# Encoder layer with windowed and differential attention and Winograd-form feed-forward

A Trainium2 kernel in Tile, and a series of changes to it. Each change is traced through the code, then its result is given.

The kernel splits float32 operands into high and low float32r halves and builds most products from three TensorE matmuls in `mm3`. Attention and its gates go through the `Plan` object; normalisation, output projection and the first feed-forward columns go through two generators in `mid.run`. The remaining feed-forward columns run in a loop in which `prep` makes operands for seven half-size products per column, and ACT and DVE drain the PSUM tiles `X2` and `ZW`. The last matrix product walks `steps`: phases 1, 2, 5, 6, 3, 7, 4 form a seven-product scheme over quadrants, with plain remainder columns as `s1` and `s0`, and `prep_to` prepares operands a few steps ahead. Tile orders the engines by data dependencies and slot releases, and in places `tc.manual_schedule` fixes the order of DVE, ACT and SP to that of the code.

## The inputs

The reference program's inputs, by name, type and shape:

~~~text
x: float32 [1, 512, 1024]
meta_tokens: float32 [16, 1024]
pre_mix_gain: float32 [1, 1024]
w_in: float32 [1, 1024, 6656]
b_gate: float32 [1, 2048]
attn_sink: float32 [1, 16]
lambda_q1: float32 [1, 64]
lambda_k1: float32 [1, 64]
lambda_q2: float32 [1, 64]
lambda_k2: float32 [1, 64]
diff_subln_gain: float32 [1, 128]
w_branch_swa: float32 [1, 1024, 1024]
w_branch_diff: float32 [1, 1024, 1024]
w_out: float32 [1, 1024, 1024]
post_mix_gain: float32 [1, 1024]
pre_ffn_gain: float32 [1, 1024]
w_ffn_in: float32 [1, 1024, 5632]
w_ffn_out: float32 [1, 2816, 1024]
post_ffn_gain: float32 [1, 1024]
~~~

## The kernel

This version passes the check below. Parts that the changes do not touch are left out, as marked.

~~~python
from contextlib import ExitStack
import numpy as np
import concourse.bass as bass
import concourse.tile as tile
from concourse import mybir
F32 = mybir.dt.float32
F32R = mybir.dt.float32r
BF16 = mybir.dt.bfloat16
AF = mybir.ActivationFunctionType
ALU = mybir.AluOpType
AX = mybir.AxisListType
PSUM = bass.MemoryType.PSUM
P = 128
D = 1024
KT = D // P
NTOK = 512
NMETA = 16
EXT = NTOK + NMETA
HALF = EXT // 2
KX = EXT + NMETA
DFF = 2816
NFF = DFF // P
LAMBDA_INIT = 0.8 - 0.6 * 1.0
EPS = 1e-6
class Order:
    def __init__(self):
        self.t = 0.0
        self.flags = {}
        self.pend = []
    def flag(self, name):
        self.flags[name] = self.t
    def after(self, *names, lat=0.0):
        f = self.flags
        return lambda: max([f[n] for n in names], default=0.0) + lat if all(n in f for n in names) else None
    def later(self, delay, cost, fn):
        self.pend.append((self.t + delay, cost, fn))
# ... lines 37 to 74 left out
    def __init__(self, tag=None, mk=None):
        self.tag, self.mk, self.tile, self.slot = tag, mk, None, None
        self.users, self.writers, self.left = [], [], 0
    @property
    def t(self):
        if self.tile is None:
            self.tile = self.mk()
        return self.tile
class Task:
    def __init__(self, n, eng, cost, fn, prio, port, land):
        self.n, self.eng, self.cost, self.fn, self.prio, self.port, self.land = n, eng, cost, fn, prio, port, land
        self.deps, self.alloc, self.bufs, self.done, self.start = set(), [], [], None, None
class Plan:
    SLACK = {-1: 0.0, 0: 0.0, 1: 0.4, 2: 1.5, 3: 2.0, 4: 3.0, 5: 6.0, 6: 8.0, 7: 15.0}
    AFTER = dict(PE=0.22, ACT=0.07, DVE=0.07, POOL=0.12, SP=0.1)
    def __init__(self, tags):
        self.slots = {t: [0.0] * n for t, n in tags.items()}
        self.tasks, self.sigs, self.bufs, self.last = [], {}, [], {}
    def buf(self, tag=None, mk=None):
        b = Buf(tag, mk)
        self.bufs.append(b)
        return b
    def held(self, tag, tile):
        b = self.buf(tag)
        b.tile = tile
        b.slot = self.slots[tag].index(0.0)
        self.slots[tag][b.slot] = None
        return b
    def ready(self, b, t):
        k = Task(-1, "SP", 0.0, None, 0, False, 0.0)
        k.start = k.done = t
        b.writers.append(k)
# ... lines 107 to 133 left out
    def run(self):
# ... lines 135 to 138 left out
        while any(todo.values()):
            best = None
            for e, ks in todo.items():
# ... lines 142 to 168 left out
                if best is None or t < best[0]:
                    best = (t, k)
            assert best is not None, "tasks wait for each other: %s" % [
                (k.n, k.eng, k.fn.__qualname__, [b.tag for b in k.alloc]) for ks in todo.values() for k in ks
                if all(d.done is not None for d in k.deps)]
# ... lines 174 to 192 left out
def encoder(ctx, tc, I, out, dbg=None):
# ... lines 194 to 196 left out
    def dump(name, ap):
        if name in dbg:
            sp.dma_start(out=dbg[name], in_=ap)
    const = ctx.enter_context(tc.tile_pool(name="const", bufs=1))
    wp = ctx.enter_context(tc.tile_pool(name="wp", bufs=3))
    big = ctx.enter_context(tc.tile_pool(name="big", bufs=1))
    def sub_hi(lo, src, hi, eng=None):
        (eng or dve).tensor_tensor(out=lo, in0=src, in1=hi.bitcast(F32), op=ALU.subtract)
    def split(hi, lo, src, scale=None, eng=None):
        if scale is None:
            act.copy(out=hi, in_=src)
            sub_hi(lo, src, hi, eng)
        else:
            act.activation(out=hi, in_=src, func=AF.Copy, scale=scale)
            dve.scalar_tensor_tensor(out=lo, in0=src, scalar=scale, in1=hi.bitcast(F32),
                                     op0=ALU.mult, op1=ALU.subtract)
    nw = [0]
    def load_w(src, k=KT, dst=None):
        raw = wp.tile([P, k, D // k], F32, tag="wr", name="wr", bufs=RB)
        sp.dma_start(out=raw, in_=src.rearrange("p (k c) -> p k c", k=k))
        if dst is None:
            dst = [wp.tile([P, k, D // k], F32R, tag=t, name=t) for t in ("wh", "wl")]
# ... lines 219 to 226 left out
    def mm_t(n):
        return max(0.109, n / 2400.0 + 0.0135)
    def mm3(ps, a, b, first, last, **more):
        ah, al = a
        bh, bl = b
        pe.matmul(out=ps, lhsT=ah, rhs=bh, start=first, stop=False, **more)
        pe.matmul(out=ps, lhsT=ah, rhs=bl, start=False, stop=False, **more)
        pe.matmul(out=ps, lhsT=al, rhs=bh, start=False, stop=last, **more)
    def proj_g(ps, w, x, c0, c1):
        for k in range(KT):
            mm3(ps, (w[0][:, k, :], w[1][:, k, :]), (x[0][:, k, c0:c1], x[1][:, k, c0:c1]),
                k == 0, k == KT - 1)
            yield 3 * mm_t(c1 - c0), 0.0
    def proj(*a):
        for _ in proj_g(*a):
            pass
    def rsqrt_cols(pl, ss, n, scale, tag, extra=None, bufs=1):
        m = ss.shape[1]
        v, h, y, z = (pl.tile([P, m], F32, tag=tag + c, name=tag + c, bufs=bufs) for c in "vhyz")
# ... lines 246 to 258 left out
    ident = const.tile([P, P], F32, name="ident")
    ones = const.tile([P, P], F32R, name="ones")
    vec = const.tile([P, 8 + 16 + 16 + 3], F32, name="vec")
    hb = const.tile([P, 16], F32, name="hb")
    nsink = const.tile([P, 16], F32, name="nsink")
    g08 = const.tile([P, 1], F32, name="g08")
    nlam = const.tile([P, 1], F32, name="nlam")
    qsc = const.tile([P, 1], F32, name="qsc")
    mhalf = const.tile([P, 8], F32, name="mhalf")
    epsc = const.tile([P, 1], F32, name="epsc")
    mgain = vec[:, 0:8]
    low, sign = vec[:, 41:42], vec[:, 42:43]
    zero = const.tile([P, 256], F32, name="zero")
    NB = 8
    LAT = dict(norm=8.32)
    RB = 3
    RT = 5
# ... lines 276 to 278 left out
    zp = ctx.enter_context(tc.tile_pool(name="zp", bufs=1))
    at = tc.tile_pool(name="at", bufs=1)
    atp = at.__enter__()
    rot = atp.tile([P, 3, EXT], F32, name="rot")
    rbc = atp.tile([P, EXT], F32, name="rbc")
    ps = ctx.enter_context(tc.tile_pool(name="ps", bufs=1, space=PSUM))
    swap = tc.tile_pool(name="sa", bufs=2, space=PSUM)
    sap = swap.__enter__()
    sd = []
    def s_one():
        return sap.tile([P, 512], F32, tag="Sw", name="Sw")
    def s_two(name):
        if not sd:
            swap.__exit__(None, None, None)
            sd.append(ctx.enter_context(tc.tile_pool(name="sd", bufs=1, space=PSUM)))
        return sd[0].tile([P, 2, 512], F32, tag="S", name=name)
    def pr_t(n=512):
        t = ps.tile([P, 512], F32, tag="pr", name="pr", bufs=3)
        return t[:, 0:n]
    def tr_t():
        return ps.tile([P, 512], F32, tag="tr", name="tr", bufs=2)
    start = tc.manual_schedule(engines={mybir.EngineType.DVE, mybir.EngineType.Activation, mybir.EngineType.SP})
    start.__enter__()
    warm = atp.tile([P, P], BF16, tag="rt", name="warm", bufs=RT)
    dve.memset(warm, 0.0)
    wps = ps.tile([P, 512], F32, tag="av", name="wps")
    for _ in range(60):
        pe.matmul(out=wps[:, 0:P], lhsT=warm, rhs=warm, start=True, stop=True)
    xh = big.tile([P, KT, EXT], F32R, tag="xh", name="xh")
    xl = big.tile([P, KT, EXT], F32R, tag="xl", name="xl")
    X = (xh, xl)
    xn = big.tile([P, 4, D], F32, tag="t1", name="xn")
    xm = big.tile([NMETA, D], F32, tag="oh", name="xm")
    sp.dma_start(out=vec, in_=I["vec"])
    xr = [zp.tile([P, 2, EXT], F32, tag="kk", name="xr", bufs=4) for _ in range(4)]
    def x_load(k):
        sp.dma_start(out=xr[k // 2][:, k % 2], in_=I["xT"][k])
    def x_split(k):
        r = xr[k // 2][:, k % 2]
        act.activation(out=xh[:, k, :], in_=r, func=AF.Copy, scale=mgain[:, k:k + 1])
        dve.scalar_tensor_tensor(out=xl[:, k, :], in0=r, scalar=mgain[:, k:k + 1],
                                 in1=xh[:, k, :].bitcast(F32), op0=ALU.mult, op1=ALU.subtract)
    def w_half(w, n, h):
        if h == 0:
            w.extend([wp.tile([P, KT, P], F32, tag="wr", name="wr", bufs=RB),
                      wp.tile([P, KT, P], F32R, tag="wh", name="wh"), wp.tile([P, KT, P], F32R, tag="wl", name="wl")])
        ks = slice(h * KT // 2, (h + 1) * KT // 2)
        sp.dma_start(out=w[0][:, ks], in_=I["w_in"][n].rearrange("p (k c) -> p k c", k=KT)[:, ks])
        split(w[1][:, ks], w[2][:, ks], w[0][:, ks])
# ... lines 328 to 339 left out
    wV = load_w(I["w_in"][2], dst=[atp.tile([P, KT, P], F32R, tag="p", name="wV", bufs=2) for _ in range(2)])
# ... lines 341 to 351 left out
    onesf = atp.tile([P, P], F32, tag="rt", name="onesf", bufs=RT)
# ... lines 353 to 366 left out
    ss = const.tile([P, 5], F32, name="ss")
    pool.memset(ss, 1.0)
    for t in range(5):
        src, n = (xn[:, t], P) if t < 4 else (xm, NMETA)
        jk = atp.tile([P, D], BF16, tag="rt", name="jk", bufs=RT)
# ... lines 372 to 376 left out
    kraw = [atp.tile([P, EXT], F32, tag="q", name="kraw", bufs=8) for _ in range(2)]
# ... lines 378 to 382 left out
    rps = ps.tile([P, 512], F32, tag="av", name="rps")
    for t in range(4):
        rb = atp.tile([P, P], F32, tag="rt", name="rb", bufs=RT)
        dve.tensor_copy(out=rb, in_=rst[:, t:t + 1].broadcast_to([P, P]))
        pe.transpose(out=rps[:, t * P:(t + 1) * P], in_=rb, identity=ident)
    rb = atp.tile([P, P], F32, tag="rt", name="rb", bufs=RT)
# ... lines 389 to 395 left out
    lt = atp.tile([P, 4, 64], F32, tag="rt", name="lt", bufs=RT)
    sp.dma_start(out=lt, in_=I["lam"])
    lj = atp.tile([P, 2, 64], F32, tag="rt", name="lj", bufs=RT)
    ls = const.tile([P, 2], F32, name="ls")
# ... lines 400 to 405 left out
    bd1 = atp.tile([P, 512], F32R, tag="rt", name="bdm", bufs=RT)
    for c in range(2):
        pool.tensor_copy(out=bd1[:, c * 256:(c + 1) * 256], in_=zero)
    mk1 = atp.tile([P, 416], F32, tag="rt", name="mk1", bufs=RT)
    mk2 = atp.tile([P, 400], F32, tag="rt", name="mk2", bufs=RT)
# ... lines 411 to 416 left out
    def sb(tag, shape, dt, name, n, pool_=None):
        return buf(tag, lambda: (pool_ or atp).tile(shape, dt, tag=tag, name=name, bufs=n))
    def bank(tag, n, name):
        return buf(tag, lambda: ps.tile([P, 512], F32, tag=tag, name=name, bufs=n))
# ... lines 421 to 434 left out
    def products(w, x, xb, c0, c1, dep=()):
        wh, wl = w
        pb = bank("pr", 3, "pr")
        for k in range(KT):
            T("PE", 3 * mm_t(c1 - c0),
              lambda k=k: mm3(pb.t[:, 0:c1 - c0], (wh.t[:, k, :], wl.t[:, k, :]),
                              (x[0][:, k, c0:c1], x[1][:, k, c0:c1]), k == 0, k == KT - 1),
              r=[wh, wl] + xb, w=[pb], dep=dep, prio=20 + nfill[0])
        return pb
    def rope_t(hl, pa, pb, c0, n, p0, o0, scale, more=False):
        ta = sb("ta", [P, 2, HALF], F32, "ta", 2)
        tb = sb("tb", [P, 2, HALF], F32, "tb", 1)
        m = 2 * n / 528.0
        def half(t, src, i):
            dve.tensor_tensor(out=t.t[:, :, 0:n], in0=src.t[:, p0:p0 + n].unsqueeze(1).broadcast_to([P, 2, n]),
                              in1=rot[:, i:i + 2, c0:c0 + n], op=ALU.mult)
        def low(o, n):
            dve.scalar_tensor_tensor(out=hl.t[:, :, 1, o:o + n], in0=ta.t[:, :, 0:n], scalar=scale,
                                     in1=hl.t[:, :, 0, o:o + n].bitcast(F32), op0=ALU.mult, op1=ALU.subtract)
        def high(o, n):
            act.activation(out=hl.t[:, :, 0, o:o + n], in_=ta.t[:, :, 0:n], func=AF.Copy, scale=scale)
# ... lines 456 to 465 left out
    def move(out, in_, r, w, dep=(), land=2.7):
        return T("SP", 0.6, lambda: sp.dma_start(out=out().bitcast(F32), in_=in_().bitcast(F32)), r=r, w=w, dep=dep,
                 prio=2, land=land)
    X_ = []
    w3 = [pl.held(t, x) for t, x in zip(("wh", "wl"), wV2)]
    def v_scaled(pv):
        vt = sb("vt", [P, EXT], F32, "VT", 1)
        for h in range(2):
            cs = slice(h * HALF, (h + 1) * HALF)
            T("DVE", 0.43, lambda h=h, cs=cs: dve.tensor_tensor(out=vt.t[:, cs], in0=pv[h].t[:, 0:HALF], in1=rbc[:, cs],
                                                               op=ALU.mult), r=[pv[h]], w=[vt], prio=4)
        return vt
# ... lines 478 to 488 left out
        def blocks():
            for b in range(4):
                pe.transpose(out=tr.t[:, b * P:(b + 1) * P], in_=vt.t[:, NMETA + b * P:NMETA + (b + 1) * P],
                             identity=ident)
        T("PE", 0.44, blocks, r=[vt], w=[tr], dep=dep, prio=8)
        return tr, tm
    def split_t(hi, lo, src, r, wh_, wl_, ca=0.59, cd=0.69, prio=1, chain=None):
        T("ACT", ca, lambda: act.copy(out=hi(), in_=src()), r=r, w=[wh_], prio=prio, chain=chain)
        T("DVE", cd, lambda: sub_hi(lo(), src(), hi()), r=r + [wh_], w=[wl_], prio=prio)
    VS, VM = [], []
# ... lines 499 to 512 left out
    oh = big.tile([P, KT, NTOK], F32R, tag="oh", name="oh")
    ol = big.tile([P, KT, NTOK], F32R, tag="ol", name="ol")
    OH = [buf() for _ in range(16)]
    Sw2 = [s_one(), s_one()]
    S0 = pl.held("S", Sw2)
    aTm = atp.tile([P, 512], F32R, tag="am", name="aTm")
    for c in range(2):
        act.copy(out=aTm[:, c * 256:(c + 1) * 256], in_=zero)
    AM = buf()
    BD = [AM, pl.held("rt", bd1)]
    MK = [pl.held("rt", t) for t in (mk1, mk2)]
    PV = [pl.held("tr", t) for t in pV]
    for b in MK:
        pl.ready(b, 5.0)
    ROT = buf()
    T("DVE", 1.84, lambda: dve.tensor_tensor(out=rot, in0=rot, in1=rbc.unsqueeze(1).broadcast_to([P, 3, EXT]),
                                             op=ALU.mult), w=[ROT], prio=5)
    KB = []
    KR = [buf(None, lambda t=t: t) for t in kraw]
# ... lines 532 to 534 left out
    for g in range(4):
        K = sb("kk", [P, 2, KX], F32R, "KK", 4, zp)
# ... lines 537 to 540 left out
    BLK = [
# ... lines 542 to 546 left out
    QS, PT, HH = {}, {}, {}
    Ssteps, Ttr = {}, {}
    def small(shape, name):
        b = buf(None, lambda: atp.tile([P] + shape, F32, tag=name, name=name, bufs=4))
        return b
# ... lines 552 to 566 left out
    def s_swa(u):
# ... lines 568 to 578 left out
        for hh in range(4):
            h = 4 * g + hh
            S = buf("Sh")
            def prod(hh=hh, S=S):
                for x in range(2):
                    pe.matmul(out=Sw2[S.slot][:, 0:nk], lhsT=QS[g][hh].t[:, i * P:(i + 1) * P],
                              rhs=KB[g].t[:, x, r0:r1], start=(x == 0), stop=(x == 1))
# ... lines 586 to 601 left out
    def t_swa(u):
# ... lines 603 to 605 left out
        O = bank("av", 1, "O")
# ... lines 607 to 626 left out
            def trans(o=o, tr=tr):
                for hh in range(4):
                    pe.transpose(out=tr.t[:, hh * P:(hh + 1) * P], in_=pt.t[:, hh, o:o + P], identity=ident)
# ... lines 630 to 653 left out
    t1 = big.tile([P, KT, NTOK], F32, tag="t1", name="t1")
    tanhs = []
    def gate(j):
        pg = products(weights(I["w_in"][36 + j]), X, X_, NMETA, EXT)
        T("DVE", 0.69, lambda: dve.tensor_tensor(out=t1[:, j, :], in0=pg.t, in1=rbc[:, NMETA:EXT], op=ALU.mult),
          r=[pg], w=[T1[j]], prio=4)
        tanhs.append(T("ACT", 0.73, lambda: act.activation(out=t1[:, j, :], in_=t1[:, j, :], func=AF.Tanh, scale=0.5,
                                                           bias=hb[:, j:j + 1]), w=[T1[j]], prio=7))
    heads = {}
    def qk(h):
# ... lines 664 to 673 left out
        for c in range(2):
            K = sb("kk", [P, 2, EXT], F32R, "Kd", 4, zp)
            Q = sb("q", [P, EXT], F32R, "Qd", 8)
            for i in range(2):
                move(lambda i=i, K=K: K.t[32 * i:32 * i + 32], lambda i=i, c=c: hl.t[64 + 32 * c:96 + 32 * c, i, :, 0:EXT],
                     [hl], [K])
            move(lambda K=K: K.t[64:128], lambda K=K: K.t[0:64], [], [K], land=4.0)
            for i in range(2):
                for x in range(2):
                    b = 2 * x + i
                    hd["moved"] = move(lambda b=b, Q=Q: Q.t[32 * b:32 * b + 32, 0:NTOK],
                         lambda i=i, x=x, c=c: hl.t[32 * c:32 * c + 32, i, x, NMETA:EXT], [hl], [Q])
            hd["Q"].append(Q)
            hd["K"].append(K)
    def vd(h):
        hd = heads.setdefault(h, {})
        early = heads[h - 2]["Av"][0:1] if h >= 2 else Ssteps[6 + 8 * h][-1:]
        dep = heads[h - 2]["Av"][-3:-2] if h >= 2 else Ttr[7 + 8 * h][-1:]
        w = weights(I["w_in"][14 + 3 * h], early)
        vt = v_scaled([products(w, X, X_, s * HALF, (s + 1) * HALF, early) for s in range(2)])
        tr, tm = v_transposed(vt, dep)
        V = sb("v", [P, 2, 4, P], F32R, "Vd", 2)
# ... lines 696 to 702 left out
    def s_diff(h):
        hd = heads[h]
        Q, K = hd["Q"], hd["K"]
# ... lines 706 to 708 left out
        A = [buf() for _ in range(4)]
        nm, den, rc = (small([2, 4], n) for n in ("nm", "den", "rc"))
        hd["S"] = []
        for c in range(2):
            for i in range(4):
                S = buf("S", lambda: s_two("Sd"))
                def prod(c=c, i=i, S=S):
                    for s in range(2):
                        for x in range(2):
                            pe.matmul(out=S.t[:, s, 0:HALF], lhsT=Q[c].t[:, i * P:(i + 1) * P],
                                      rhs=K[c].t[:, x, s * HALF:(s + 1) * HALF], start=(x == 0), stop=(x == 1))
                hd["S"].append(T("PE", 0.12 + 4 * mm_t(HALF), prod, r=[Q[c], K[c]], w=[S], prio=1))
                one = slice(i, i + 1)
                p, pw, kp = ((lambda: pp[1].t), [pp[1]], []) if c else (a[i], [A[i]], [pp[0] if i == 3 else pa])
                T("DVE", 0.71, lambda S=S, c=c, one=one: dve.tensor_reduce(
# ... lines 724 to 734 left out
                else:
# ... lines 736 to 738 left out
                    T("DVE", 0.77, lambda p=p, i=i, one=one: dve.scalar_tensor_tensor(
                        out=a[i](), in0=p(), scalar=rc.t[:, 1, one], in1=a[i](), op0=ALU.mult, op1=ALU.add),
                      r=pw, w=[A[i]], keep=[pp[0] if i == 3 else pa], on=[("m", h, i)], prio=0, port=True)
        hd["a"], hd["A"], hd["keep"] = a, A, [pa, pp[0]]
    lnx, dd, results, B1 = [], [], [], []
    def t_diff(h):
        hd = heads[h]
        a, A, V, m = hd["a"], hd["A"], hd["V"], hd["m"]
        O = bank("av", 1, "Od")
        hd["Av"] = []
        for kb in range(5):
# ... lines 750 to 752 left out
            def trans(o=o, kk=kk, tr=tr):
                for i in range(4):
                    pe.transpose(out=tr.t[0:kk, i * P:(i + 1) * P], in_=a[i]()[:, o:o + kk], identity=ident)
# ... lines 756 to 764 left out
            def high(kb=kb, ah=ah):
                for x in range(2):
                    pe.matmul(out=O.t, lhsT=V.t[:, x, kb], rhs=ah.t, start=(kb == 0 and x == 0), stop=False)
            hd["Av"].append(T("PE", 2 * mm_t(512), high, r=[ah, V], w=[O], prio=0))
            hd["Av"].append(T("PE", mm_t(512), lambda kb=kb, al=al: pe.matmul(
# ... lines 770 to 777 left out
        def sums():
            pe.matmul(out=mp.t, lhsT=ones, rhs=sh.t, start=True, stop=False)
            pe.matmul(out=mp.t, lhsT=ones, rhs=sl.t, start=False, stop=True)
# ... lines 781 to 789 left out
        T("DVE", 0.69, lambda: dve.scalar_tensor_tensor(out=z.t, in0=z.t, scalar=-0.5, in1=v.t, op0=ALU.mult, op1=ALU.mult),
          r=[v], w=[z], prio=5, port=True)
        T("DVE", 0.69, lambda: dve.scalar_tensor_tensor(out=y.t, in0=z.t, scalar=1.5, in1=y.t, op0=ALU.add, op1=ALU.mult),
          r=[z], w=[y], prio=5, port=True)
        T("DVE", 0.75, lambda: dve.scalar_tensor_tensor(out=ob.t, in0=ob.t, scalar=g08, in1=y.t, op0=ALU.mult, op1=ALU.mult),
          r=[y], w=[ob], prio=5, port=True)
        def hi():
            if not dd:
                dd.append(big.tile([P, KT, NTOK], F32R, tag="oh", name="dh"))
                dd.append(big.tile([P, KT, NTOK], F32R, tag="ol", name="dl"))
            act.copy(out=dd[0][:, h, :], in_=ob.t)
        D_ = buf()
# ... lines 802 to 804 left out
    def behind(ins, before):
        for b in before:
            tc.add_manual_dep(ins.ins, b.ins.name,
                              mybir.DependencyInfo(mybir.DependencyClass.NoSync, mybir.DependencyReason.DATA),
                              reason="table set")
    def b1(j):
        pb = products(weights(I["w_bs"][j], Ttr[14][-1:]), (oh, ol), OH, 0, NTOK)
        B1.append(T("DVE", 0.69, lambda: dve.scalar_tensor_tensor(out=t1[:, j, :], in0=t1[:, j, :], scalar=1.0, in1=pb.t,
                                                                  op0=ALU.add, op1=ALU.mult),
                    r=[pb], w=[T1[j]], prio=4))
    def gate2(js, tag, n, early, dep):
        z = sb(tag, [P, len(js), NTOK], F32, "z2", n, zp)
        for x, j in enumerate(js):
            pg = products(weights(I["w_in"][44 + j], early), X, X_, NMETA, EXT, dep)
            def ev(x=x, j=j, pg=pg):
                z2[j] = z.t[:, x, :]
                dve.tensor_tensor(out=z2[j], in0=pg.t, in1=rbc[:, NMETA:EXT], op=ALU.mult)
            T("DVE", 0.69, ev, r=[pg], w=[], keep=[z], prio=4)
# ... lines 823 to 828 left out
    for u in range(16):
        s_swa(u)
        t_swa(u)
        if u in (1, 5):
            q_swa(2 + u // 4)
        for j in {0: (2,), 1: (3,), 2: (4,), 8: (5,)}.get(u, ()):
            gate(j)
    for c in range(2):
# ... lines 837 to 861 left out
    gate2((6, 7), "kk", 4, S6[3:4], S6[5:6])
    gate2((0, 1, 2, 3), "hl", 1, S6[7:8], [heads[7]["moved"]])
    with tc.manual_schedule(engines={mybir.EngineType.DVE, mybir.EngineType.Activation, mybir.EngineType.SP,
                                     mybir.EngineType.Pool}):
        pl.run()
    dh, dl = dd
# ... lines 868 to 870 left out
    mh = big.tile([P, KT, NTOK], F32R, tag="xh", name="mh")
    ml = big.tile([P, KT, NTOK], F32R, tag="xl", name="ml")
    at.__exit__(None, None, None)
    tl = ctx.enter_context(tc.tile_pool(name="tl", bufs=1))
    def bd_products(b, ks):
        for k in ks:
            mm3(b[1], (b[0][0][:, k, :], b[0][1][:, k, :]), (dh[:, k, :], dl[:, k, :]), k == 0, k == KT - 1)
    first = [(load_w(I["w_bd"][j]), pr_t()) for j in range(2)]
    for b in first:
        bd_products(b, range(KT - 1))
    for j in range(KT):
        b = first[j] if j < 2 else (load_w(I["w_bd"][j]), pr_t())
        bd_products(b, range(KT - 1 if j < 2 else 0, KT))
        pb = b[1]
        dve.scalar_tensor_tensor(out=z2[j], in0=z2[j], scalar=1.0, in1=pb, op0=ALU.add, op1=ALU.mult)
        dve.tensor_tensor(out=t1[:, j, :], in0=t1[:, j, :], in1=z2[j], op=ALU.add)
        split(mh[:, j, :], ml[:, j, :], t1[:, j, :], scale=0.5)
    dump("mh", mh.bitcast(F32))
    nb = {"acc": 0, "wk": 0}
    def acc_t():
        n = nb["acc"] % 4
        nb["acc"] += 1
        if n < 2:
            return tr_t()
        if n == 2:
            nb["S"] = s_two("acc")
        return nb["S"][:, n - 2]
    def wk_t():
        nb["wk"] += 1
        return pr_t() if nb["wk"] % 4 else ps.tile([P, 512], F32, tag="av", name="wk")
    gb = [zp.tile([P, D], F32, tag="kk", name="gb", bufs=4) for n in range(2)]
    xrow = zp.tile([P, 2, D], F32, tag="hl", name="xrow")
    h2 = big.tile([P, 4, D], F32, tag="t1", name="h2")
    uh = big.tile([P, KT, NTOK], F32R, tag="oh", name="uh")
    ul = big.tile([P, KT, NTOK], F32R, tag="ol", name="ul")
    U = (uh, ul)
    def two(tag, n, name):
        return tl.tile([P, 2, 512], F32R, tag=tag, name=name, bufs=n)
    woh = tl.tile([P, 16, 512], F32R, tag="T", name="woh").rearrange("p (k s) c -> p k s c", s=2)
# ... lines 910 to 912 left out
    def wout(k):
        if k == 0:
            wts[0] = load_w(I["w_out"][0], k=2)
            return
        raw = wp.tile([P, 2, 512], F32, tag="wr", name="wr", bufs=RB)
        sp.dma_start(out=raw, in_=I["w_out"][k].rearrange("p (k c) -> p k c", k=2))
        wts[k] = woh[:, k - 1], wol[k - 1]
        split(*wts[k], raw)
    accs = {}
    def out_step(t, k, first, last):
        ts = slice(t * P, (t + 1) * P)
        for s in range(2):
            mm3(accs[t][s], (mh[:, k, ts], ml[:, k, ts]), (wts[k][0][:, s], wts[k][1][:, s]), first, last)
    mid = Order()
    for k in range(KT):
        wout(k)
    def m_out():
# ... lines 930 to 942 left out
        for c0, c1 in ((0, 256), (256, 512)):
            yield mid.after(("u", c0 // P), ("u", c0 // P + 1), lat=1.5)
            for j in range(NSPLIT):
                yield from ffn_in(j, c0, c1)
        for j in range(NSPLIT, NPLAIN):
            yield from ffn_in(j, 0, NTOK)
    def m_norm():
        for t in range(4):
# ... lines 951 to 957 left out
            sq2 = tl.tile([P, 2], F32, tag="sq2", name="sq2", bufs=2)
            for s in range(2):
                jk = tl.tile([P, D], BF16, tag="up", name="jk2", bufs=2)
                act.activation(out=jk[:, 0:512], in_=acc[s], func=AF.Square, accum_out=sq2[:, s:s + 1])
            dve.tensor_tensor(out=sq2[:, 0:1], in0=sq2[:, 0:1], in1=sq2[:, 1:2], op=ALU.add)
            r = rsqrt_cols(tl, sq2[:, 0:1], P, 1.0 / D, "r1", bufs=2)
            for s in range(2):
                cs = slice(s * 512, (s + 1) * 512)
                dve.scalar_tensor_tensor(out=h2[:, t, cs], in0=acc[s], scalar=r, in1=gb[0][:, cs],
                                         op0=ALU.mult, op1=ALU.mult)
                dve.tensor_tensor(out=h2[:, t, cs], in0=h2[:, t, cs], in1=xn[:, cs], op=ALU.add)
            s3 = tl.tile([P, 1], F32, tag="s3", name="s3", bufs=2)
            jk = tl.tile([P, D], BF16, tag="up", name="jk3", bufs=2)
# ... lines 971 to 975 left out
            for s in range(2):
# ... lines 977 to 980 left out
                trv = tr.rearrange("p (k t) -> p k t", k=4)
                ts = slice(t * P, (t + 1) * P)
                split(uh[:, 4 * s:4 * s + 4, ts], ul[:, 4 * s:4 * s + 4, ts], trv)
                if not uT:
                    uT.extend(zp.tile([P, 4, 256], F32, tag="kk", name="uT", bufs=4) for _ in range(2))
                if t == 2 and s == 0:
                    x = big.tile([P, KT, 256], F32, tag="xl", name="uT")
                    uT.extend([x[:, 0:4], x[:, 4:8]])
                act.copy(out=uT[s + t // 2 * 2][:, :, t % 2 * P:(t % 2 + 1) * P], in_=trv)
                yield 0.44, 0.0
            mid.flag(("u", t))
    NSPLIT = 3
    NPLAIN = 5
    hf = {}
    def hid(j):
        x = j // KT if j < 2 * KT else 2 + (j - 2 * KT) // 2
        if x not in hf:
            hf[x] = (big.tile([P, KT, NTOK], F32, tag=("xh", "xl")[x], name="hid") if x < 2 else
                     tl.tile([P, 2, 512], F32, tag="hr", name="hid", bufs=3))
        return hf[x][:, j - KT * x if x < 2 else j % 2, :]
    def ffn_in(j, c0, c1):
        n = c1 - c0
        wg = load_w(I["w_fi"][j])
        wu = load_w(I["w_fi"][NFF + j])
        pg, pu = (x[:, 0:n] for x in ((tr_t(), tr_t()) if j == NPLAIN - 1 else (wk_t(), wk_t())))
        yield from proj_g(pg, wg, U, c0, c1)
        yield from proj_g(pu, wu, U, c0, c1)
        sg = tl.tile([P, NTOK], F32, tag="sg", name="sg", bufs=2)[:, 0:n]
        act.activation(out=sg, in_=pg, func=AF.Silu)
        dve.tensor_tensor(out=hid(j)[:, c0:c1], in0=sg, in1=pu, op=ALU.mult)
    mid.run([m_norm(), m_out()])
    TM = tl.tile([P, 4, 2, 4, 256], F32R, tag="T", name="TM")
    B11, B21, B12, B22 = uT
    def combine(i, x, y, op):
        t = tl.tile([P, 4, 256], F32, tag="sx", name="tf", bufs=4)
        dve.tensor_tensor(out=t, in0=x, in1=y, op=op)
        split(TM[:, i, 0], TM[:, i, 1], t)
        return t
    t1_ = combine(0, B12, B11, ALU.subtract)
    t2_ = combine(1, B22, t1_, ALU.subtract)
    combine(2, B22, B12, ALU.subtract)
    combine(3, B21, t2_, ALU.subtract)
    def u_part(k, c):
        return [x[:, 4 * k:4 * k + 4, 256 * c:256 * c + 256] for x in U]
    RHS = [u_part(0, 0), u_part(1, 0), u_part(1, 1), *((TM[:, i, 0], TM[:, i, 1]) for i in (3, 0, 1, 2))]
    nx = [0]
    def pair():
        nx[0] += 1
        return zp.tile([P, 2, 512], F32R, tag="kk", name="sx", bufs=4) if nx[0] % 2 else two("sx", 4, "sx")
    def prep(j):
        g = wp.tile([P, KT, P], F32, tag="wr", name="wg", bufs=RB)
        u = wp.tile([P, KT, P], F32, tag=("wh", "wl")[j % 2], name="wu")
# ... lines 1033 to 1036 left out
        gh, gl = (wp.tile([P, D], F32R, tag=t, name=t) for t in ("wh", "wl"))
        act.copy(out=gh, in_=g)
        S = zp.tile([P, 4, 512], F32, tag="hl", name="S")
        g1, g2, u1, u2 = g[:, 0:512], g[:, 512:], u[:, 0:512], u[:, 512:]
        dve.tensor_tensor(out=S[:, 0], in0=u1, in1=u2, op=ALU.add)
        dve.tensor_tensor(out=S[:, 1], in0=S[:, 0], in1=g1, op=ALU.subtract)
        sub_hi(gl, g, gh)
        dve.tensor_tensor(out=S[:, 2], in0=g1, in1=u1, op=ALU.subtract)
        dve.tensor_tensor(out=S[:, 3], in0=g2, in1=S[:, 1], op=ALU.subtract)
        ha, la, uu, hb_, lb = (pair() for _ in range(5))
        split(ha, la, S[:, 0:2])
        split(uu[:, 0], uu[:, 1], u2)
        split(hb_, lb, S[:, 2:4])
        return [(gh[:, 0:512], gl[:, 0:512]), (gh[:, 512:], gl[:, 512:]), (hb_[:, 1], lb[:, 1]), (uu[:, 0], uu[:, 1]),
                (ha[:, 0], la[:, 0]), (ha[:, 1], la[:, 1]), (hb_[:, 0], lb[:, 0])]
    def product(o, n, lhs, first=True):
        lhs, rhs = [x.rearrange("p (k c) -> p k c", k=4) for x in lhs[n - 1]], RHS[n - 1]
        for k in range(4):
            mm3(o, (lhs[0][:, k], lhs[1][:, k]), (rhs[0][:, k], rhs[1][:, k]), first and k == 0, k == 3,
                skip_group_check=not first)
    def finish(j, w, X_, ZW, s12, up):
        product(ZW[:, 256:512], 3, w, first=False)
        sg = tl.tile([P, NTOK], F32, tag="sg", name="sg", bufs=2)
        dve.tensor_tensor(out=sg, in0=ZW, in1=s12, op=ALU.add)
        act.activation(out=sg, in_=sg, func=AF.Silu)
        dve.tensor_tensor(out=hid(j), in0=sg, in1=up, op=ALU.mult)
    NC = NFF // 2
    NH = 4
    PLAIN = range(2 * NH, NC)
    tags = iter(("wr", "wh", "wl") * 40)
    def slot(dt=F32R):
        t = next(tags)
        return wp.tile([P, 2, 512], dt, tag=t, name="f" + t, bufs=RB)
    def w_fo(dst, s, c):
        sp.dma_start(out=dst, in_=I["w_fo"][s * NC + c].rearrange("p (k c) -> p k c", k=2))
    def streamed(s, c):
        raw = slot(F32)
        w_fo(raw, s, c)
        return raw
    hq = []
    quad = {}
    def quadrants():
        b = tl.tile([P, 16, 512], F32, tag="T", name="b21")
        quad[21], quad[12] = b[:, 0:KT], b[:, KT:]
        quad[11] = big.tile([P, KT, 512], F32, tag="oh", name="b11")
        quad[22] = big.tile([P, KT, 512], F32, tag="ol", name="b22")
        for q in ((21,), (12, 11), (22,)):
            for c in range(NH):
                for x in q:
                    w_fo(quad[x][:, 2 * c:2 * c + 2], x % 10 - 1, (x // 10 - 1) * NH + c)
    sets, aset, Ssum = {}, {}, []
    BEHIND = {(2, 2): [("T1", 0)], (2, 3): [("T1", 1)],
              (5, 1): [("T2", 0), ("S2", 0)], (5, 3): [("T2", 1), ("S2", 1)], (6, 1): [("S4", 0)], (6, 2): [("S4", 1)],
              (3, 1): [("T3", 0)], (3, 2): [("T3", 1)], (7, 1): [("T4", 0)], (7, 3): [("T4", 1)]}
    def a_split(ph, h, src):
        tag = ("sx", "kk")[h]
        hi, lo = ((tl if tag == "sx" else zp).tile([P, 4, 256], F32R, tag=tag, name="fa", bufs=4) for _ in range(2))
        split(hi, lo, src)
        aset[ph, h] = hi, lo
    def b_split(ph, c, src):
        hi, lo = slot(), slot()
        split(hi, lo, src)
        sets[ph, c] = hi, lo
    def parts(h):
        ks = slice(4 * h, 4 * h + 4)
        return [hq[x][:, ks, y * 256:(y + 1) * 256] for x in range(2) for y in range(2)]
    def add(what, h):
        ks = slice(4 * h, 4 * h + 4)
        a11, a21, a12, a22 = parts(h)
        t, b12, b21, b22 = (quad[x][:, ks] if quad else None for x in (11, 12, 21, 22))
        if not Ssum:
            Ssum.append(zp.tile([P, KT, 256], F32, tag="hl", name="fS"))
        S = Ssum[0][:, ks]
        o, x, y = dict(S1=(S, a21, a22), S2=(S, S, a11), S3=(a21, a11, a21), S4=(a12, a12, S),
                       T1=(t, b12, t), T2=(t, b22, t), T3=(b12, b22, b12), T4=(b21, b21, t))[what]
        dve.tensor_tensor(out=o, in0=x, in1=y, op=ALU.add if what == "S1" else ALU.subtract)
    def f_prep(ph, c):
        h = c // 2
        b = {1: None, 2: 21, 5: 11, 6: 11, 3: 22, 7: 12, 4: 21}[ph]
        b_split(ph, c, quad[b][:, 2 * c:2 * c + 2] if b else streamed(0, c))
        if c % 2 == 0:
            a11, a21, a12, a22 = parts(h)
            a_split(ph, h, {1: a11, 2: a12, 3: a12, 4: a22, 7: a21}.get(ph) if ph not in (5, 6) else
                    Ssum[0][:, 4 * h:4 * h + 4])
        for what in BEHIND.get((ph, c), ()):
            add(*what)
    def f_step(o, ph, c, start):
        (ah, al), (bh, bl) = aset[ph, c // 2], sets[ph, c]
        for t in range(2):
            for k in range(2):
                x, ts = 2 * (c % 2) + k, slice(t * P, (t + 1) * P)
                mm3(o[t], (ah[:, x, ts], al[:, x, ts]), (bh[:, k], bl[:, k]), start and c == 0 and k == 0,
                    c == NH - 1 and k == 1, skip_group_check=True)
    prev = None
    w = prep(NPLAIN)
    for j in range(NPLAIN, NFF):
        nw_ = prep(j + 1) if j + 1 < NFF else None
        X2, ZW = wk_t()[:, 0:256], wk_t()
        s12 = tl.tile([P, 512], F32, tag="s12", name="s12", bufs=2)
        up = tl.tile([P, 512], F32, tag="up", name="up", bufs=2)
        u3 = tl.tile([P, 256], F32, tag="u3", name="u3", bufs=2)
        product(X2, 1, w)
        act.copy(out=s12[:, 0:256], in_=X2)
        product(ZW[:, 0:256], 2, w)
        if prev:
            product(prev[2], 4, prev[1], first=False)
            act.copy(out=prev[5][:, 0:256], in_=prev[2])
        product(X2, 6, w, first=False)
        act.copy(out=s12[:, 256:512], in_=X2)
        product(ZW[:, 256:512], 5, w)
        if prev:
            finish(*prev)
        if nw_ is None:
            hq.extend(hf[x] for x in range(2))
            for c in range(2):
                f_prep(1, c)
        product(X2, 7, w, first=False)
        act.copy(out=u3, in_=X2)
        dve.tensor_tensor(out=up[:, 256:512], in0=ZW[:, 256:512], in1=u3, op=ALU.add)
        prev = (j, w, X2, ZW, s12, up)
        w = nw_
    FX = [wk_t(), wk_t()]
    f_prep(1, 2)
    start = tc.manual_schedule(engines={mybir.EngineType.DVE, mybir.EngineType.Activation, mybir.EngineType.SP})
    start.__enter__()
    f_step(FX, 1, 0, True)
    product(prev[2], 4, prev[1], first=False)
    act.copy(out=prev[5][:, 0:256], in_=prev[2])
    f_prep(1, 3)
    for h in range(2):
        add("S1", h)
    f_step(FX, 1, 1, True)
    finish(*prev)
    quadrants()
    gb2 = [tl.tile([P, 512], F32, tag="s12", name="gb2", bufs=2) for _ in range(2)]
    for s in range(2):
        sp.dma_start(out=gb2[s], in_=I["gains"][:, 2, s * 512:(s + 1) * 512])
    fo = tl.tile([P, 2, 4], F32, name="fo")
    FZ = s_two("FZ")
    FZ = [FZ[:, 0], FZ[:, 1]]
    FW3, FW5 = [tr_t(), tr_t()], [wk_t(), wk_t()]
    snap, ph_, wps_ = {}, {}, {}
    def hid_split(c):
        if 0 not in ph_:
            x = big.tile([P, KT, 512], F32R, tag="ol", name="ph")
            y = zp.tile([P, 4, 512], F32R, tag="hl", name="ph")
            for n, z in enumerate((x[:, 0:4], x[:, 4:8], y)):
                ph_[n] = z[:, 0:2], z[:, 2:4]
        hi, lo = ph_[c - PLAIN[0]]
        split(hi, lo, hf[2 + c - PLAIN[0]])
    def p_prep(s, c):
        raw = streamed(s, c)
        hi, lo = slot(), slot()
        split(hi, lo, raw)
        wps_[s, c] = hi, lo
        if s == 1:
            hid_split(c)
            if c > PLAIN[0]:
                add("S3", c - PLAIN[0] - 1)
    def p_step(o, t, s, c, last):
        hi, lo = ph_[c - PLAIN[0]]
        w, ts = wps_[s, c], slice(t * P, (t + 1) * P)
        for k in range(2):
            mm3(o, (hi[:, k, ts], lo[:, k, ts]), (w[0][:, k], w[1][:, k]), False, last and k == 1,
                skip_group_check=True)
    def snapshot(n, src, tag):
        snap[n] = [tl.tile([P, 512], F32, tag=tag, name="snap", bufs=2) for _ in range(2)]
        for t in range(2):
            act.copy(out=snap[n][t], in_=src[t])
    def square(t, s, src):
        jk = tl.tile([P, 512], BF16, tag="u3", name="jk4", bufs=2)
        act.activation(out=jk, in_=src, func=AF.Square, accum_out=fo[:, s, t:t + 1])
    f = []
    def early(t, src, add):
        if not f:
            f.append(big.tile([P, 4, D], F32, tag="xh", name="f"))
        y = f[0][:, t, 512:]
        dve.tensor_tensor(out=y, in0=src, in1=add, op=ALU.add)
        square(t, 0, y)
        dve.tensor_tensor(out=y, in0=y, in1=gb2[1], op=ALU.mult)
        dve.tensor_scalar(out=fo[:, 0, t:t + 1], in0=fo[:, 0, t:t + 1], scalar1=1.0 / D, scalar2=EPS,
                          op0=ALU.mult, op1=ALU.add)
    steps = [(ph, c) for ph in (1, 2, 5, 6, 3) for c in range(NH)] + [("s1", c) for c in PLAIN] + \
        [(ph, c) for ph in (7, 4) for c in range(NH)] + [("s0", c) for c in PLAIN]
    ready = [4]
    def prep_to(n):
        while ready[0] < min(n, len(steps)):
            ph, c = steps[ready[0]]
            f_prep(ph, c) if isinstance(ph, int) else p_prep(int(ph[1]), c)
            ready[0] += 1
    dest = {1: FX, 2: FZ, 5: FW5, 6: FX, 3: FW3, 7: FX, 4: FX}
    for i, (ph, c) in enumerate(steps):
        if i < 2:
            continue
        prep_to(i + (2 if i < 4 or not isinstance(ph, int) else 3))
        if ph == "s0":
            continue
        if ph == "s1":
            for t in range(4):
                p_step((FW3 + FW5)[t], t, 1, c, c == PLAIN[-1])
            continue
        f_step(dest[ph], ph, c, ph in (1, 5))
        if ph == 7 and c < 2:
            early(c, FW3[c], snap[5][c])
        if c == NH - 1:
            if ph in (1, 6):
                for t in range(2):
                    act.copy(out=(FZ if ph == 1 else FW3)[t], in_=FX[t])
            elif ph in (5, 7):
                snapshot(ph, FW5 if ph == 5 else FX, "sg" if ph == 5 else "up")
            if ph == 7:
                for t in range(2, 4):
                    early(t, FW5[t - 2], snap[7][t - 2])
    f = f[0]
    for t in range(4):
        o = (FZ + FX)[t]
        for c in PLAIN:
            p_step(o, t, 0, c, c == PLAIN[-1])
        square(t, 1, o)
        r = rsqrt_cols(tl, fo[:, 1, t:t + 1], P, 1.0 / D, "r3", extra=fo[:, 0, t:t + 1], bufs=2)
        dve.tensor_tensor(out=f[:, t, 0:512], in0=o, in1=gb2[0], op=ALU.mult)
        for x in range(2):
            cx = slice(x * 512, (x + 1) * 512)
            dve.scalar_tensor_tensor(out=f[:, t, cx], in0=f[:, t, cx], scalar=r, in1=h2[:, t, cx],
                                     op0=ALU.mult, op1=ALU.add)
            sp.dma_start(out=out[t * P:(t + 1) * P, cx], in_=f[:, t, cx])
    start.__exit__(None, None, None)
    manual.__exit__(None, None, None)
def _tiles(w, cols):
    w = w[:, cols].reshape(KT, P, -1, P)
    return np.ascontiguousarray(w.transpose(2, 1, 0, 3)).reshape(-1, P, D)
# ... lines 1268 to 1281 left out
def prepare(**a):
# ... lines 1283 to 1306 left out
    cs, sn = (np.tile(fn(ang), (4, 1)).astype(np.float32) for fn in (np.cos, np.sin))
# ... lines 1308 to 1311 left out
    L = np.where(k >= q, 0, big).astype(np.float32)
    R = np.where(k <= q, 0, big).astype(np.float32)
    Z = lambda n: np.zeros((P, n), np.float32)
# ... lines 1315 to 1317 left out
def build(nc, arrays, tile_mod, dbg_shapes=()):
    I = {}
    for n, v in arrays.items():
        I[n] = nc.dram_tensor(f"in_{n}_dram", v.shape, mybir.dt.from_np(v.dtype), kind="ExternalInput").ap()
    out = nc.dram_tensor("out_0_dram", (NTOK, D), F32, kind="ExternalOutput").ap()
    dbg = {n: nc.dram_tensor(f"dbg_{n}", s, F32, kind="ExternalOutput").ap() for n, s in dbg_shapes}
    with tile_mod.TileContext(nc, schedule_with_timeline_sim=True) as tc:
        with ExitStack() as ctx:
            encoder(ctx, tc, I, out, dbg)
def kernel(**inputs):
    import concourse.bacc as _bacc
    import concourse.tile as _tile
    from concourse.bass_utils import run_bass_kernel_spmd as _run
    d = prepare(**inputs)
    nc = _bacc.Bacc("TRN2", target_bir_lowering=False, num_devices=1, dynamic_dma_scratch_size=1024)
    build(nc, d, _tile)
    r = _run(nc, [{f"in_{n}_dram": v for n, v in d.items()}], core_ids=[0])
    return r.results[0]["out_0_dram"].reshape(1, NTOK, D)
~~~

## The check

Each version is built for the chip and then run in the instruction-level simulator with its race detector on. The run must end, and the outputs must be finite and agree with the reference within bounds. A version can fail by a data race (a PSUM bank conflict among them), a semaphore race, a deadlock, NaN or inf, wrong values, a read of memory that it has not written, or a refusal by the build. The simulator fills memory that was never written with NaN and refuses most reads of bytes that still belong to an earlier tile. Tile gives a tile its slot at its first write; tiles of one tag take their slots in the order in which the code first writes them, while other ready work may be reordered; a deadlock over slots is found when the kernel is built.

## Change 1, to the kernel above

~~~diff
--- before.py
+++ after.py
@@ -1085,7 +1085,7 @@
                 for x in q:
                     w_fo(quad[x][:, 2 * c:2 * c + 2], x % 10 - 1, (x // 10 - 1) * NH + c)
     sets, aset, Ssum = {}, {}, []
-    BEHIND = {(2, 2): [("T1", 0)], (2, 3): [("T1", 1)],
+    BEHIND = {(2, 0): [("S1", 0), ("S1", 1)], (2, 2): [("T1", 0)], (2, 3): [("T1", 1)],
               (5, 1): [("T2", 0), ("S2", 0)], (5, 3): [("T2", 1), ("S2", 1)], (6, 1): [("S4", 0)], (6, 2): [("S4", 1)],
               (3, 1): [("T3", 0)], (3, 2): [("T3", 1)], (7, 1): [("T4", 0)], (7, 3): [("T4", 1)]}
     def a_split(ph, h, src):
@@ -1103,7 +1103,7 @@
     def add(what, h):
         ks = slice(4 * h, 4 * h + 4)
         a11, a21, a12, a22 = parts(h)
-        t, b12, b21, b22 = (quad[x][:, ks] if quad else None for x in (11, 12, 21, 22))
+        t, b12, b21, b22 = (quad[x][:, ks] for x in (11, 12, 21, 22))
         if not Ssum:
             Ssum.append(zp.tile([P, KT, 256], F32, tag="hl", name="fS"))
         S = Ssum[0][:, ks]
@@ -1162,11 +1162,9 @@
     f_step(FX, 1, 0, True)
     product(prev[2], 4, prev[1], first=False)
     act.copy(out=prev[5][:, 0:256], in_=prev[2])
-    f_prep(1, 3)
-    for h in range(2):
-        add("S1", h)
     f_step(FX, 1, 1, True)
     finish(*prev)
+    f_prep(1, 3)
     quadrants()
     gb2 = [tl.tile([P, 512], F32, tag="s12", name="gb2", bufs=2) for _ in range(2)]
     for s in range(2):
~~~

The S1 sums move from before the last `finish` into the `BEHIND` entry for phase (2, 0), `f_prep(1, 3)` moves to after that `finish`, and `add` reads `quad` unconditionally. Two things are to be checked: whether every reader of `Ssum[0]` comes after the S1 writes and every `add` after `quadrants()`, and whether the slots that `f_prep(1, 3)` takes are released by reads already issued.

`ready = [4]` makes `prep_to` begin with step 4, `(2, 0)`, prepared at i = 3, after `quadrants()` has filled all four keys of `quad`. No `add` comes sooner, so `quad[x][:, ks]` finds its key every time. Both halves of S1 are written there. The first read of `Ssum[0]` is the `a_split` of (5, 0), step 8, prepared at i = 6; S2 and S4 follow. S1 still sees the old operands: S3 overwrites a21 only in `p_prep`, steps 21 and 22, and nothing overwrites a22.

`f_prep(1, 3)` makes slot calls 9, 10 and 11: one `wr`, one `wh`, one `wl`, each with three slots held by c = 0, 1, 2. Each `raw` is read only by its own `split`. `sets[1, 0]` and `sets[1, 1]` are read by the two `f_step(FX, 1, ...)` calls written above, which frees two of three slots in `wh` and `wl`. c = 3 is odd, so no `fa` tile is taken. `finish`, ahead of it on DVE and ACT, waits on product 3, which reads only `prep` tiles and `U`. No wait runs back to `f_prep(1, 3)`.

Verdict: it passes the check.

Result: the version passed the check.

## Change 2, on top of change 1

~~~diff
--- before.py
+++ after.py
@@ -1085,9 +1085,6 @@
                 for x in q:
                     w_fo(quad[x][:, 2 * c:2 * c + 2], x % 10 - 1, (x // 10 - 1) * NH + c)
     sets, aset, Ssum = {}, {}, []
-    BEHIND = {(2, 0): [("S1", 0), ("S1", 1)], (2, 2): [("T1", 0)], (2, 3): [("T1", 1)],
-              (5, 1): [("T2", 0), ("S2", 0)], (5, 3): [("T2", 1), ("S2", 1)], (6, 1): [("S4", 0)], (6, 2): [("S4", 1)],
-              (3, 1): [("T3", 0)], (3, 2): [("T3", 1)], (7, 1): [("T4", 0)], (7, 3): [("T4", 1)]}
     def a_split(ph, h, src):
         tag = ("sx", "kk")[h]
         hi, lo = ((tl if tag == "sx" else zp).tile([P, 4, 256], F32R, tag=tag, name="fa", bufs=4) for _ in range(2))
@@ -1097,29 +1094,39 @@
         hi, lo = slot(), slot()
         split(hi, lo, src)
         sets[ph, c] = hi, lo
-    def parts(h):
-        ks = slice(4 * h, 4 * h + 4)
-        return [hq[x][:, ks, y * 256:(y + 1) * 256] for x in range(2) for y in range(2)]
-    def add(what, h):
-        ks = slice(4 * h, 4 * h + 4)
-        a11, a21, a12, a22 = parts(h)
-        t, b12, b21, b22 = (quad[x][:, ks] for x in (11, 12, 21, 22))
-        if not Ssum:
-            Ssum.append(zp.tile([P, KT, 256], F32, tag="hl", name="fS"))
-        S = Ssum[0][:, ks]
-        o, x, y = dict(S1=(S, a21, a22), S2=(S, S, a11), S3=(a21, a11, a21), S4=(a12, a12, S),
-                       T1=(t, b12, t), T2=(t, b22, t), T3=(b12, b22, b12), T4=(b21, b21, t))[what]
-        dve.tensor_tensor(out=o, in0=x, in1=y, op=ALU.add if what == "S1" else ALU.subtract)
     def f_prep(ph, c):
-        h = c // 2
+        h, first = c // 2, c % 2 == 0
+        ks, bs = slice(4 * h, 4 * h + 4), slice(2 * c, 2 * c + 2)
+        a11, a21, a12, a22 = (hq[x][:, ks, y * 256:(y + 1) * 256] for x in range(2) for y in range(2))
+        def tt(out, x, y, op):
+            dve.tensor_tensor(out=out, in0=x, in1=y, op=op)
+        if ph in (5, 6, 4) and first:
+            t1_, b12, b21, b22 = (quad[x][:, ks] for x in (11, 12, 21, 22))
+            if ph == 5:
+                tt(t1_, b12, t1_, ALU.subtract)
+            elif ph == 6:
+                tt(t1_, b22, t1_, ALU.subtract)
+            else:
+                tt(b21, b21, t1_, ALU.subtract)
+        if first:
+            if ph == 5:
+                if not Ssum:
+                    Ssum.append(zp.tile([P, KT, 256], F32, tag="hl", name="fS"))
+                tt(Ssum[0][:, ks], a21, a22, ALU.add)
+            elif ph == 6:
+                tt(Ssum[0][:, ks], Ssum[0][:, ks], a11, ALU.subtract)
+            elif ph == 3:
+                tt(a12, a12, Ssum[0][:, ks], ALU.subtract)
+            elif ph == 7:
+                tt(a21, a11, a21, ALU.subtract)
         b = {1: None, 2: 21, 5: 11, 6: 11, 3: 22, 7: 12, 4: 21}[ph]
-        b_split(ph, c, quad[b][:, 2 * c:2 * c + 2] if b else streamed(0, c))
-        if c % 2 == 0:
-            a11, a21, a12, a22 = parts(h)
-            a_split(ph, h, {1: a11, 2: a12, 3: a12, 4: a22, 7: a21}.get(ph) if ph not in (5, 6) else
-                    Ssum[0][:, 4 * h:4 * h + 4])
-        for what in BEHIND.get((ph, c), ()):
-            add(*what)
+        b_split(ph, c, quad[b][:, bs] if b else streamed(0, c))
+        if first:
+            a_split(ph, h, {1: a11, 2: a12, 3: a12, 4: a22, 7: a21}.get(ph) if ph not in (5, 6) else Ssum[0][:, ks])
+        if ph == 3 and c == NH - 1:
+            for x in range(2):
+                y = slice(4 * x, 4 * x + 4)
+                tt(quad[12][:, y], quad[22][:, y], quad[12][:, y], ALU.subtract)
     def f_step(o, ph, c, start):
         (ah, al), (bh, bl) = aset[ph, c // 2], sets[ph, c]
         for t in range(2):
@@ -1157,14 +1164,11 @@
         w = nw_
     FX = [wk_t(), wk_t()]
     f_prep(1, 2)
-    start = tc.manual_schedule(engines={mybir.EngineType.DVE, mybir.EngineType.Activation, mybir.EngineType.SP})
-    start.__enter__()
     f_step(FX, 1, 0, True)
     product(prev[2], 4, prev[1], first=False)
     act.copy(out=prev[5][:, 0:256], in_=prev[2])
     f_step(FX, 1, 1, True)
     finish(*prev)
-    f_prep(1, 3)
     quadrants()
     gb2 = [tl.tile([P, 512], F32, tag="s12", name="gb2", bufs=2) for _ in range(2)]
     for s in range(2):
@@ -1189,8 +1193,6 @@
         wps_[s, c] = hi, lo
         if s == 1:
             hid_split(c)
-            if c > PLAIN[0]:
-                add("S3", c - PLAIN[0] - 1)
     def p_step(o, t, s, c, last):
         hi, lo = ph_[c - PLAIN[0]]
         w, ts = wps_[s, c], slice(t * P, (t + 1) * P)
@@ -1216,7 +1218,7 @@
                           op0=ALU.mult, op1=ALU.add)
     steps = [(ph, c) for ph in (1, 2, 5, 6, 3) for c in range(NH)] + [("s1", c) for c in PLAIN] + \
         [(ph, c) for ph in (7, 4) for c in range(NH)] + [("s0", c) for c in PLAIN]
-    ready = [4]
+    ready = [3]
     def prep_to(n):
         while ready[0] < min(n, len(steps)):
             ph, c = steps[ready[0]]
@@ -1232,10 +1234,11 @@
         if ph == "s1":
             for t in range(4):
                 p_step((FW3 + FW5)[t], t, 1, c, c == PLAIN[-1])
+            if c == PLAIN[-1]:
+                for t in range(2):
+                    early(t, FW3[t], snap[5][t])
             continue
         f_step(dest[ph], ph, c, ph in (1, 5))
-        if ph == 7 and c < 2:
-            early(c, FW3[c], snap[5][c])
         if c == NH - 1:
             if ph in (1, 6):
                 for t in range(2):
@@ -1258,7 +1261,6 @@
             dve.scalar_tensor_tensor(out=f[:, t, cx], in0=f[:, t, cx], scalar=r, in1=h2[:, t, cx],
                                      op0=ALU.mult, op1=ALU.add)
             sp.dma_start(out=out[t * P:(t + 1) * P, cx], in_=f[:, t, cx])
-    start.__exit__(None, None, None)
     manual.__exit__(None, None, None)
 def _tiles(w, cols):
     w = w[:, cols].reshape(KT, P, -1, P)
~~~

The `add`/`BEHIND` sums move into `f_prep`, the last manual schedule goes, `f_prep(1, 3)` joins `prep_to`, and the first two `early` calls follow the `s1` steps. Two things are to be checked: whether each in-place sum in `hq`, `quad` and `Ssum` follows the last read of the old value, and whether `f` can take the `xh` slot given the later-written reads of `a11`.

`quad[11]` becomes T1 at (5, 0) and (5, 2) and T2 at (6, 0) and (6, 2), each half after phase 5's `b_split` has read it. `quad[12]` becomes T3 at (3, 3), after T1 used it; `quad[21]` changes at (4, 0) and (4, 2), after phase 2's splits. `Ssum` turns to S2 in phase 6, after phase 5's `a_split`. a12 changes in phase 3, after phase 2 read it, and a21 in phase 7, after S1. Each old value has had its last read.

`f` needs the one `xh` slot, held by `hf[0]`, which contains a11 and a21. At i = 22 `prep_to(24)` ends with (7, 0), so the first `early` is written before `f_prep(7, 2)`, whose subtraction and `a_split` still read `hf[0]`. Those reads need two `kk` slots, freed by `f_step` of (6, 2) and (6, 3), and nothing that `early` writes: phase 7 accumulates in `FX`, not `FW3`. With `start` gone, no printed line keeps DVE or ACT in code order here; the entry of `manual` is left out, but `start` would have been needless had `manual` covered them. So the ready reads pass the waiting `early`, `hf[0]` is released, and `f` takes the slot.

Verdict: it passes the check.

Result: the version passed the check.

## Change 3, on top of change 1

~~~diff
--- before.py
+++ after.py
@@ -990,7 +990,7 @@
                 yield 0.44, 0.0
             mid.flag(("u", t))
     NSPLIT = 3
-    NPLAIN = 5
+    NPLAIN = 4
     hf = {}
     def hid(j):
         x = j // KT if j < 2 * KT else 2 + (j - 2 * KT) // 2
@@ -1056,6 +1056,8 @@
                 skip_group_check=not first)
     def finish(j, w, X_, ZW, s12, up):
         product(ZW[:, 256:512], 3, w, first=False)
+        gated(j, ZW, s12, up)
+    def gated(j, ZW, s12, up):
         sg = tl.tile([P, NTOK], F32, tag="sg", name="sg", bufs=2)
         dve.tensor_tensor(out=sg, in0=ZW, in1=s12, op=ALU.add)
         act.activation(out=sg, in_=sg, func=AF.Silu)
~~~

`NPLAIN` drops to 4, so column 4 goes through `prep` and the seven products instead of `ffn_in`, and `finish` calls a new `gated`. Two things are to be checked: whether the last column's `pair()` tiles leave `sx` and `kk` slots for every `fa` tile without a circular wait, and whether the `tr_t` banks that column 3 now takes in `ffn_in` are free of earlier readers by then.

`pair()` sends odd calls to `kk` and even calls to `sx`, four slots each. Eighteen preps make 90 calls; column 21 has 86 to 90, so ha, uu and lb lie in `sx`, la and `hb_` in `kk`. `f_prep(1, 0)` asks `sx` for two `fa` tiles after column 20's `finish` and column 21's products 6 and 5. Only uu (product 4) and lb (products 7 and 3) await reads: 2 + 2 = 4 slots. Product 4 stands behind `f_step(FX, 1, 0, True)`, but the `fa` tiles need no slot from it. In `kk`, `f_prep(1, 2)` finds only `hb_` with a later reader: 1 + 2 = 3. By (2, 0) all three products have been issued.

Column 3 takes both `tr` slots in `ffn_in(j, 0, NTOK)`, after the pass that yields `mid.after` on `("u", 2)` and `("u", 3)`. `m_norm` sets each flag below its reads of `acc[s]` and `trv`. `proj_g` then writes all 512 columns. ScalarE writes leave the written-bits alone (the Trainium skill, "PSUM — Partial Sum Buffer"), so phase 3 adds to the copies seeded in `FW3`.

Verdict: it passes the check.

Result: the version passed the check.

## Change 4, on top of change 2

~~~diff
--- before.py
+++ after.py
@@ -990,7 +990,7 @@
                 yield 0.44, 0.0
             mid.flag(("u", t))
     NSPLIT = 3
-    NPLAIN = 5
+    NPLAIN = 4
     hf = {}
     def hid(j):
         x = j // KT if j < 2 * KT else 2 + (j - 2 * KT) // 2
@@ -1056,6 +1056,8 @@
                 skip_group_check=not first)
     def finish(j, w, X_, ZW, s12, up):
         product(ZW[:, 256:512], 3, w, first=False)
+        gated(j, ZW, s12, up)
+    def gated(j, ZW, s12, up):
         sg = tl.tile([P, NTOK], F32, tag="sg", name="sg", bufs=2)
         dve.tensor_tensor(out=sg, in0=ZW, in1=s12, op=ALU.add)
         act.activation(out=sg, in_=sg, func=AF.Silu)
~~~

The plain feed-forward columns drop from five to four, adding one pass of the seven-product loop, and `gated` is split out of `finish`. Two things are to be checked: whether the shifted `pair()` alternation leaves `fa` tiles slots in `sx` and `kk` under any order the scheduler may choose without the manual schedule, and whether `X2`, `ZW` and `FX` get `wk_t` banks whose previous readers are done.

Columns 4 to 21 make 18 preps and 90 `pair()` calls. Column 20 has la and `hb_` in `sx`; column 21 adds ha, uu and lb there. Slots of a tag are granted in code order, so the two `fa` tiles of `f_prep(1, 0)` need three of these five released. They are la and `hb_` of column 20, last read by product 5 and by `finish`, and column 21's ha, read by products 6 and 5. All three reads stand above `f_prep(1, 0)` and none uses an `fa` tile, so no schedule closes a circle. In `kk`, ha, uu and lb of column 20 are among those released before `f_prep(1, 2)`. From phase 2 on, each `fa` pair follows the `f_step` calls that read its predecessor.

`ffn_in` now makes 12 `wk_t` calls instead of 14, since column 3 uses `tr_t`, and the loop makes 36 instead of 34: 48 either way. The four banks return every second pair. Up to column 20, column j's `X2` and `ZW` have their last readers in iteration j + 1, at `act.copy(out=prev[5][:, 0:256], in_=prev[2])` and `finish(*prev)`. `FX` takes column 20's pair, drained in iteration 21.

Verdict: it passes the check.

Result: the version passed the check.
